# A change to a kernel

A Trainium2 kernel in Tile. Each change is traced through the code before it is run; then its result is given, and at the end why.

## The inputs

From the reference program:

~~~python
D_MODEL = 1024
BATCH = 1
SEQ = 256
DEPTH = 2
N_MIXERS = 2
N_ML_LAYERS = (DEPTH + 1) // 2
N_NSA_LAYERS = DEPTH // 2
RMS_EPS = 1e-6
LN_EPS = 1e-6
NEG_INF = -1e30
ML_INNER = 2 * D_MODEL
ML_HEADS = 4
ML_DH = ML_INNER // ML_HEADS
ML_CONV = 4
ML_QKV_BLK = 4
ML_NBLK = ML_INNER // ML_QKV_BLK
ML_CHUNK = 64
NSA_HEADS = 16
NSA_GROUPS = 4
NSA_HPG = NSA_HEADS // NSA_GROUPS
NSA_DK = 64
NSA_DV = 64
NSA_INNER = NSA_HEADS * NSA_DV
NSA_PROJ = NSA_HEADS * NSA_DK + 6 * NSA_GROUPS * NSA_DK + NSA_INNER + 3 * NSA_HEADS
ROPE_DIM = NSA_DK // 4
ROPE_THETA = 500000.0
CMP_BLOCK = 32
CMP_STRIDE = 16
CMP_HIDDEN = 2 * NSA_DK
SEL_BLOCK = 64
SEL_TOPK = 16
SEL_LOCAL = 2
SEL_FORCE = 1e9
SEL_Q_BLOCK = 16
WINDOW = 512
WIN_Q_BLOCK = 128
kernel_name = 'mlstm_nsa_interleaved_hybrid'
_drawn_inputs = setup_inputs
def setup_inputs(seed: int = 0) -> dict:
    key = jax.random.key(seed)
    ks = jax.random.split(key, 24)
    f32 = jnp.float32
    def nrm(k, shape, fan):
        return jax.random.normal(k, shape, f32) * fan ** -0.5
    def gain(k, shape):
        return 1.0 + 0.02 * jax.random.normal(k, shape, f32)
    def small(k, shape, s=0.02):
        return s * jax.random.normal(k, shape, f32)
    LM, LN = N_ML_LAYERS, N_NSA_LAYERS
    b_if = jnp.concatenate([small(ks[10], (LM, ML_HEADS), 0.1),
                            jnp.linspace(3.0, 6.0, ML_HEADS, dtype=f32)[None, :]
                            + small(ks[11], (LM, ML_HEADS), 0.01)], axis=-1)
    return {
        'x': jax.random.normal(ks[0], (BATCH, SEQ, D_MODEL), f32),
        'ml_norm': gain(ks[1], (LM, D_MODEL)),
        'ml_w_in': nrm(ks[2], (LM, D_MODEL, 2 * ML_INNER), D_MODEL),
        'ml_conv_w': nrm(ks[3], (LM, ML_CONV, ML_INNER), ML_CONV),
        'ml_conv_b': small(ks[4], (LM, ML_INNER)),
        'ml_w_q': nrm(ks[5], (LM, ML_NBLK, ML_QKV_BLK, ML_QKV_BLK), ML_QKV_BLK),
        'ml_w_k': nrm(ks[6], (LM, ML_NBLK, ML_QKV_BLK, ML_QKV_BLK), ML_QKV_BLK),
        'ml_w_v': nrm(ks[7], (LM, ML_NBLK, ML_QKV_BLK, ML_QKV_BLK), ML_QKV_BLK),
        'ml_w_if': nrm(ks[8], (LM, 3 * ML_INNER, 2 * ML_HEADS), 3 * ML_INNER),
        'ml_b_if': b_if,
        'ml_ln_w': gain(ks[12], (LM, ML_INNER)),
        'ml_skip': gain(ks[13], (LM, ML_INNER)),
        'ml_w_out': nrm(ks[14], (LM, ML_INNER, D_MODEL), ML_INNER),
        'nsa_norm': gain(ks[15], (LN, D_MODEL)),
        'nsa_w_in': nrm(ks[16], (LN, D_MODEL, NSA_PROJ), D_MODEL),
        'nsa_b_gate': small(ks[17], (LN, 3 * NSA_HEADS)),
        'nsa_cmp_pe': small(ks[18], (LN, 2, CMP_BLOCK, NSA_DK), 0.1),
        'nsa_cmp_w1': nrm(ks[19], (LN, 2, CMP_BLOCK * NSA_DK, CMP_HIDDEN), CMP_BLOCK * NSA_DK),
        'nsa_cmp_w2': nrm(ks[20], (LN, 2, CMP_HIDDEN, NSA_DK), CMP_HIDDEN),
        'nsa_w_out': nrm(ks[21], (LN, NSA_INNER, D_MODEL), NSA_INNER),
        'final_norm': gain(ks[22], (D_MODEL,)),
    }
def setup_inputs(seed=0):
    import zlib
    import numpy as np
    out = dict(_drawn_inputs(seed))
    spreads = {}
    factors = {'ml_conv_b': 3.558,
     'ml_ln_w': 5.882,
     'ml_skip': 8.0,
     'nsa_norm': 8.0,
     'nsa_b_gate': 22.888,
     'nsa_cmp_pe': 4.072,
     'final_norm': 8.0}
    for name, (base, spread) in spreads.items():
        noise = np.random.default_rng([zlib.crc32(name.encode()), seed]).standard_normal(out[name].shape)
        drawn = base * np.exp(spread * noise) if base else spread * noise
        out[name] = __import__('jax').numpy.asarray(drawn.astype(out[name].dtype))
    for name, factor in factors.items():
        out[name] = (out[name] * factor).astype(out[name].dtype)
    return out
~~~

## The kernel

This version passes the check below.

~~~python
from contextlib import ExitStack
import numpy as np
import concourse.bass as bass
import concourse.tile as tile
from concourse import mybir
from concourse._compat import with_exitstack
F32 = mybir.dt.float32
F32R = mybir.dt.float32r
AF = mybir.ActivationFunctionType
OP = mybir.AluOpType
AX = mybir.AxisListType
PSUM = bass.MemoryType.PSUM
P = 128
S = 256
D = 1024
KT = D // P
NH = 4
DH = 512
H2 = 16
G = 4
NEG = -1e30
F4 = 8
M2 = 6
SC = 6
LOOK = 2
PSB = {"ps": 2, "pt": 2, "px": 2, "acc0": 1, "acc1": 1}
WH = 4
WR = 4
PB = 5
PV = 5
KQ = 1
AHEAD = 3
ZT = 3
WARM = 8
ON_POOL = [(i, 1) for i in list(range(24)) + list(range(24, 48, 2))]
_C = {}
def _cols(table, items):
    o = 0
    for name, n in items:
        table[name] = (o, o + n)
        o += n
    return o
NC_C = _cols(_C, [
    ("bm", 32), ("selg", 64), ("maskt", P), ("mask2", 2 * P),
    ("ones", 2), ("cos", 16), ("sin", 16), ("cmask", 32), ("cany", 2), ("hmask", 4), ("oh", 512),
])
_A = {}
NC_A = _cols(_A, [
    ("wqk", 128), ("wv", 64), ("wkrep", 256), ("convw", 64), ("convb", 16), ("lnw", 16),
    ("skip", 16), ("bif", 2),
])
_B = {}
NC_B = _cols(_B, [("g", 8), ("pe", 32), ("w2k", P), ("w2v", 64), ("bg", 48)])
def constants():
    c = np.zeros((P, NC_C), np.float32)
    p = np.arange(P)
    def put(name, a):
        lo, hi = _C[name]
        c[:a.shape[0], lo:hi] = a.reshape(a.shape[0], hi - lo)
    put("bm", p[:, None] // 4 == np.arange(32)[None, :])
    selg = np.zeros((P, 2, 32))
    for j in range(4):
        for h in range(4):
            selg[32 * j + h, 0, h] = 1.0
            selg[32 * j + 4 + h, 1, h] = 1.0
    put("selg", selg)
    oh = np.zeros((64, 4, P))
    for h in range(4):
        oh[h, h] = oh[32 + h, h] = 1.0
    put("oh", oh)
    put("maskt", np.where(p[:, None] > p[None, :], NEG, 0.0))
    m = np.where(p[None, :] > p[:, None], NEG, 0.0)
    put("mask2", np.concatenate([0.0 * m, m], 1))
    put("ones", np.ones((P, 2)))
    pos = np.arange(S, dtype=np.float32)
    inv = np.float32(500000.0) ** (-np.arange(0, 16, 2, dtype=np.float32) / np.float32(16))
    ang = pos[:, None] * inv[None, :].astype(np.float32)
    tok = lambda a: a.reshape(2, P, -1).transpose(1, 0, 2)
    put("cos", tok(np.cos(ang)))
    put("sin", tok(np.sin(ang)))
    cc = np.arange(16)
    ok = (cc[None, :] * 16 + 31 <= np.arange(S)[:, None]) & (cc[None, :] < 15)
    put("cmask", tok(np.where(ok, 0.0, NEG)))
    put("cany", tok(ok.any(1, keepdims=True).astype(np.float32)))
    put("hmask", (p // 64 * 2 + p // 16 % 2)[:, None] == np.arange(4)[None, :])
    return c
def prep(x, ml_norm, ml_w_in, ml_conv_w, ml_conv_b, ml_w_q, ml_w_k, ml_w_v, ml_w_if, ml_b_if,
         ml_ln_w, ml_skip, ml_w_out, nsa_norm, nsa_w_in, nsa_b_gate, nsa_cmp_pe, nsa_cmp_w1,
         nsa_cmp_w2, nsa_w_out, final_norm):
    o = {}
    f = np.float32
    o["x"] = x[0]
    o["cst"] = constants()
    a = np.zeros((P, NC_A), f)
    def put(dst, tab, name, v):
        lo, hi = tab[name]
        dst[:v.shape[0], lo:hi] = v.reshape(v.shape[0], hi - lo)
    own = lambda w: w[0].reshape(16, 32, 4, 4).transpose(1, 3, 0, 2).reshape(P, 16, 4)
    put(a, _A, "wqk", np.concatenate([own(ml_w_q), own(ml_w_k)], 2))
    put(a, _A, "wv", own(ml_w_v))
    wk = ml_w_k[0].reshape(16, 32, 16).transpose(1, 0, 2)
    put(a, _A, "wkrep", np.repeat(wk[:, None], 4, 1).reshape(P, 256))
    chan = lambda v: v.reshape(-1, P).T
    put(a, _A, "convw", ml_conv_w[0].reshape(4, 16, P).transpose(2, 0, 1))
    put(a, _A, "convb", chan(ml_conv_b[0]))
    put(a, _A, "lnw", chan(ml_ln_w[0]))
    put(a, _A, "skip", chan(ml_skip[0]))
    o["pk0"] = np.concatenate([np.eye(P, dtype=f), chan(ml_norm[0])], 1)
    put(a, _A, "bif", ml_b_if[0].reshape(2, 4).T)
    o["pka"] = a
    wif = np.repeat(ml_w_if[0].reshape(3, 16, 32, 1, 4, 8), 4, 3).transpose(0, 2, 3, 1, 4, 5).reshape(3, P, 16, 4, 8)
    o["wif"] = np.concatenate([np.stack([wif[0], wif[1]], 2).reshape(P, 1024), wif[2].reshape(P, 512)], 1)
    o["wi1"] = ml_w_in[0].reshape(KT, P, 16, 256).transpose(2, 1, 0, 3).reshape(16 * P, 2048)
    o["wo1"] = ml_w_out[0].reshape(4, 4, P, 2, 512).transpose(3, 0, 2, 1, 4).reshape(8 * P, 2048)
    w = nsa_w_in[0]
    q, kc, vc, ks, vs, kw, vw, z, gl = np.split(w, np.cumsum([1024] + [256] * 6 + [1024]).tolist(), 1)
    def units(m):
        n = m.shape[1]
        return m.reshape(2, 4, P, n).transpose(0, 2, 1, 3).reshape(2 * P, 4 * n)
    cat = lambda *t: np.concatenate(t, 1)
    o["wi2"] = np.concatenate([units(cat(kc, vc)), units(cat(ks, kw)), units(q[:, :512]), units(q[:, 512:])], 0)
    o["wi2v"] = np.concatenate([units(cat(vs, gl[:, :24])), units(cat(vw, gl[:, 24:]))], 0)
    o["wi2z"] = z.reshape(KT, P, 4, 256).transpose(2, 1, 0, 3).reshape(4 * P, 2048)
    o["wo2"] = nsa_w_out[0].reshape(2, 4, P, 2, 512).transpose(3, 0, 2, 1, 4).reshape(4 * P, 2048)
    o["cw1"] = nsa_cmp_w1[0].reshape(2, 16, P, P).transpose(2, 0, 1, 3).reshape(P, 4096)
    b = np.zeros((P, NC_B), f)
    put(b, _B, "g", chan(nsa_norm[0]))
    put(b, _B, "pe", nsa_cmp_pe[0].reshape(2, 16, P).transpose(2, 0, 1))
    put(b, _B, "w2k", cat(nsa_cmp_w2[0, 0], nsa_cmp_w2[0, 0]))
    put(b, _B, "w2v", nsa_cmp_w2[0, 1])
    put(b, _B, "bg", np.repeat(nsa_b_gate[0][None], P, 0))
    o["pkb"] = b
    o["fng"] = np.repeat(final_norm[None], P, 0)
    return {k: np.ascontiguousarray(v) for k, v in o.items()}
@with_exitstack
def trunk(ctx, tc, a, out, dbg=None):
    nc = tc.nc
    dbg = dbg or {}
    sb = ctx.enter_context(tc.tile_pool(name="sb", bufs=1))
    layer = [ExitStack()]
    pool = [layer[0].enter_context(tc.tile_pool(name="s1", bufs=1))]
    pp = ctx.enter_context(tc.tile_pool(name="pp", bufs=1, space=PSUM))
    uid = [0]
    def tile_of(pl, shape, dt=F32, tag=None, bufs=1, name=None):
        uid[0] += 1
        n = f"{name or tag}_{uid[0]}"
        return pl.tile(shape, dt, tag=tag or n, bufs=bufs, name=n)
    def T(*x, **k):
        return tile_of(pool[0], *x, **k)
    def TS(*x, **k):
        return tile_of(sb, *x, **k)
    def PS(shape=(P, 512), tag="ps", name="ps"):
        uid[0] += 1
        return pp.tile(list(shape), F32, tag=tag, bufs=PSB[tag], name=f"{name}_{uid[0]}")
    f32 = lambda t: t.bitcast(F32)
    V, A, GP, PE = nc.vector, nc.scalar, nc.gpsimd, nc.tensor
    def split(hi, lo, src):
        A.activation(hi, src, AF.Copy)
        V.tensor_tensor(lo, src, f32(hi), op=OP.subtract)
    pk0 = TS([P, P + KT], name="pk0")
    nc.scalar.dma_start(pk0, a["pk0"])
    xt = [TS([P, 2, 512], name="x") for _ in range(2)]
    load_x = lambda n: nc.sync.dma_start(xt[n], a["x"][:, n * 512:(n + 1) * 512].rearrange("(t p) c -> p t c", p=P))
    load_x(0)
    x_cols = lambda tb, kt: xt[kt // 4][:, tb, (kt % 4) * P:(kt % 4 + 1) * P]
    n_res = _C["oh"][0]
    cst = TS([P, n_res], name="cst")
    pka = T([P, NC_A], name="pka")
    wifs = [T([P, 16, n // 128, 8], tag="f4", bufs=F4, name="wif") for n in (1024, 512)]
    pkb = TS([P, NC_B], name="pkb")
    C = lambda n: cst[:, _C[n][0]:_C[n][1]]
    CA = lambda n: pka[:, _A[n][0]:_A[n][1]]
    CB = lambda n: pkb[:, _B[n][0]:_B[n][1]]
    ident = pk0[:, 0:P]
    gain1 = pk0[:, P:]
    def load_unit(src, row, nk, nn):
        hk = nk // 2
        halves = []
        for i in range(2):
            raw = TS([P, hk, nn], tag="wr", bufs=WR)
            if (len(loaded), i) == (0, 1):
                load_x(1)
            nc.sync.dma_start(raw.rearrange("p k n -> p (k n)"), src[row * P:(row + 1) * P, i * hk * nn:(i + 1) * hk * nn])
            hi = TS([P, hk, nn], F32R, tag="wh", bufs=WH)
            lo = TS([P, hk, nn], F32R, tag="wl", bufs=WH)
            if (len(loaded), i) in ON_POOL:
                A.activation(hi, raw, AF.Copy)
                GP.tensor_tensor(lo, raw, f32(hi), op=OP.subtract)
            else:
                split(hi, lo, raw)
            halves.append((hi, lo))
        return halves
    plan = [(a["wi1"], i, KT, 256) for i in range(16)] + [(a["wo1"], i, 4, 512) for i in range(8)]
    plan += [(a["wi2"], i, 4, 512) for i in (2, 3, 4, 5)] + [(a["wi2v"], i, 4, 280) for i in range(4)]
    plan += [(a["wi2"], i, 4, 512) for i in (0, 1, 6, 7)] + [(a["wi2z"], i, KT, 256) for i in range(4)]
    plan += [(a["wo2"], i, 4, 512) for i in (0, 2, 1, 3)]
    loaded = []
    used = [0]
    def ahead(n):
        while len(loaded) < min(n, len(plan)):
            loaded.append(load_unit(*plan[len(loaded)]))
    def next_unit(src, row_, nn):
        i = used[0]
        used[0] += 1
        assert plan[i][0] is src and plan[i][1] == row_ and plan[i][3] == nn, (i, row_, nn)
        ahead(i + 1 + LOOK)
        return loaded[i]
    warm = TS([P, P], name="warm")
    GP.memset(warm, 0.0)
    idle = PS((P, P), tag="acc1")
    for _ in range(WARM):
        PE.matmul(idle, warm, warm, start=True, stop=True)
    mhalf = TS([P, 8], name="mhalf")
    GP.memset(mhalf, -0.5)
    def rstd_of(ms, n, name):
        k = ms.shape[1]
        me = T([P, k], name=name + "me")
        V.tensor_scalar(me, ms, 1.0 / n, 1e-6, op0=OP.mult, op1=OP.add)
        r = T([P, k], name=name)
        GP.tensor_tensor(r, me, mhalf[:, 0:k], op=OP.pow)
        return r
    ahead(2)
    nc.sync.dma_start(pka, a["pka"])
    nc.sync.dma_start(cst, a["cst"][:, 0:n_res])
    for t, o_, n in zip(wifs, (0, 1024), (1024, 512)):
        nc.sync.dma_start(t.rearrange("p a b c -> p (a b c)"), a["wif"][:, o_:o_ + n])
    def transposed_half(half, src, gain):
        kts = range(half * KT // 2, (half + 1) * KT // 2)
        pss = [PS((P, 2, S), tag=t) for t in ("ps", "pt")]
        at = lambda kt: pss[kt // 2 % 2][:, kt % 2, :]
        for tb in range(2):
            for kt in kts:
                PE.transpose(at(kt)[:, tb * P:(tb + 1) * P], src(tb, kt), ident)
        for kt in kts:
            A.activation(hh[:, kt, :], at(kt), AF.Copy, scale=gain[:, kt:kt + 1])
            V.scalar_tensor_tensor(hl[:, kt, :], at(kt), gain[:, kt:kt + 1], f32(hh[:, kt, :]),
                                   op0=OP.mult, op1=OP.subtract)
    def new_h():
        return [TS([P, KT, S], F32R, tag="hT", bufs=2) for _ in range(2)]
    hh, hl = new_h()
    for half in range(2):
        transposed_half(half, x_cols, gain1)
    def squares(ss, n, tb):
        junk = T([P, 512], tag="sq", bufs=1, name="junk")
        A.activation(junk, xt[n][:, tb, :], AF.Square, accum_out=ss[:, tb, n:n + 1])
    def token_scale(ss, name):
        ms = T([P, 2], name=name + "ms")
        V.tensor_reduce(ms, ss, axis=AX.X, op=OP.add)
        return rstd_of(ms, D, name)
    onesq = TS([P, P], name="onesq")
    GP.memset(onesq, 1.0)
    def token_rows(r, bank, **place):
        dg = T([P, 2, P], name="dg", **place)
        ps = PS((P, S), tag=bank)
        for tb in range(2):
            V.tensor_scalar(dg[:, tb, :], ident, r[:, tb:tb + 1], None, op0=OP.mult)
            PE.matmul(ps[:, tb * P:(tb + 1) * P], onesq, dg[:, tb, :], start=True, stop=True)
        return ps, dg
    ss1 = T([P, 2, 2], name="ss1")
    for n in range(2):
        for tb in range(2):
            squares(ss1, n, tb)
    r1 = token_scale(ss1, "r1")
    rb1 = T([P, S], name="rb1")
    V.tensor_copy(rb1, token_rows(r1, "acc1")[0])
    rb1h = T([P, S], name="rb1h")
    V.tensor_scalar(rb1h, rb1, 0.5, None, op0=OP.mult)
    spread = lambda r: r[:, None, :].to_broadcast([P, 2, S])
    bm = C("bm")[:, None, :, None].to_broadcast([P, 4, 32, 4])
    def blockdiag(src, dt, tag):
        t = T([P, 4, 32, 4], dt, tag="m2", bufs=M2)
        GP.tensor_tensor(t, src[:, :, None, :].to_broadcast([P, 4, 32, 4]), bm, op=OP.mult)
        return t.rearrange("p c n j -> p c (n j)")
    def project_channels(src, row, evac):
        halves = next_unit(src, row, 256)
        ps = PS((P, 2, S), tag="px")
        for k in range(KT):
            for c in range(2):
                hi, lo = halves[k // 4]
                wh, wl = hi[:, k % 4, c * P:(c + 1) * P], lo[:, k % 4, c * P:(c + 1) * P]
                mm = lambda l, r, **kw: PE.matmul(ps[:, c, :], l, r, skip_group_check=True, **kw)
                mm(wh, hh[:, k, :], start=k == 0 and c == 0, stop=False)
                mm(wh, hl[:, k, :], start=False, stop=False)
                mm(wl, hh[:, k, :], start=False, stop=k == KT - 1)
        evac(ps)
    gps = PS((P, S), tag="acc0")
    xcs, vs1, scs = [], [], []
    convw = CA("convw").rearrange("p (t c) -> p t c", t=4)
    for h in range(NH):
        xin = T([P, 4, S + 3], tag="xin", bufs=2)
        GP.memset(xin[:, :, 0:3], 0.0)
        for u in range(2):
            project_channels(a["wi1"], 2 * h + u,
                             lambda ps, u=u: V.tensor_tensor(xin[:, 2 * u:2 * u + 2, 3:], ps, spread(rb1), op=OP.mult))
        if h == 0:
            wqk = CA("wqk").rearrange("p (c i) -> p c i", c=16)
            wv = CA("wv").rearrange("p (c i) -> p c i", c=16)
            atmp = T([P, 16, 4, 4], tag="f4", bufs=F4, name="atmp")
            V.tensor_tensor(atmp, CA("wkrep").rearrange("p (c i j) -> p c i j", c=16, i=4),
                            wqk[:, :, 0:4, None].to_broadcast([P, 16, 4, 4]), op=OP.mult)
            AT = T([P, 16, 4], name="AT")
            V.tensor_reduce(AT, atmp.rearrange("p c i j -> p c j i"), axis=AX.X, op=OP.add)
            ATh = T([P, 16, 4], F32R, name="ATh")
            ATl = T([P, 16, 4], F32R, name="ATl")
            split(ATh, ATl, AT)
            weff = []
            for wgt, wif, nq in ((wqk, wifs[0], 2), (wv, wifs[1], 1)):
                tmp = T([P, 16, nq * 4, 8], tag="f4", bufs=F4, name="wtmp")
                V.tensor_tensor(tmp, wif, wgt[:, :, :, None].to_broadcast([P, 16, nq * 4, 8]), op=OP.mult)
                we = T([P, 16, 32], tag="m2", bufs=M2, name="weff")
                GP.memset(we, 0.0)
                V.tensor_reduce(we[:, :, 0:8], tmp.rearrange("p c i g -> p c g i"), axis=AX.X, op=OP.add)
                weff.append(we)
        bdh = blockdiag(ATh[:, 4 * h:4 * h + 4, :].bitcast(F32), F32R, "bdh")
        bdl = blockdiag(ATl[:, 4 * h:4 * h + 4, :].bitcast(F32), F32R, "bdl")
        bdv = blockdiag(wv[:, 4 * h:4 * h + 4, :], F32, "bdv")
        xc = T([P, 4, S], tag="f4", bufs=F4, name="xc")
        for c in range(4):
            ct = 4 * h + c
            V.tensor_scalar(xc[:, c, :], xin[:, c, 0:S], convw[:, 0, ct:ct + 1], CA("convb")[:, ct:ct + 1],
                            op0=OP.mult, op1=OP.add)
            for tap in range(1, 4):
                V.scalar_tensor_tensor(xc[:, c, :], xin[:, c, tap:tap + S], convw[:, tap, ct:ct + 1],
                                       xc[:, c, :], op0=OP.mult, op1=OP.add)
        A.activation(xc, xc, AF.Silu)
        xch = T([P, 4, S], F32R, tag="r4", bufs=8)
        xcl = T([P, 4, S], F32R, tag="r4", bufs=8)
        split(xch, xcl, xc)
        qh = T([P, 4, S], F32R, tag="r4", bufs=8)
        ql = T([P, 4, S], F32R, tag="r4", bufs=8)
        q32 = T([P, 4, P], tag="q32", bufs=1)
        for c2 in range(2):
            ps = PS((P, 2, S))
            for c in range(2):
                k = 2 * c2 + c
                PE.matmul(ps[:, c, :], bdh[:, k, :], xch[:, k, :], start=True, stop=False)
                PE.matmul(ps[:, c, :], bdh[:, k, :], xcl[:, k, :], start=False, stop=False)
                PE.matmul(ps[:, c, :], bdl[:, k, :], xch[:, k, :], start=False, stop=True)
            split(qh[:, 2 * c2:2 * c2 + 2, :], ql[:, 2 * c2:2 * c2 + 2, :], ps)
            A.activation(q32[:, 2 * c2:2 * c2 + 2, :], ps[:, :, P:S], AF.Copy)
        v = T([P, 2, DH], tag="f4", bufs=F4, name="v")
        for tb in range(2):
            ps = PS(tag="pt")
            for c in range(4):
                PE.matmul(ps[:, c * P:(c + 1) * P], xin[:, c, 3 + tb * P:3 + (tb + 1) * P], bdv[:, c, :],
                          start=True, stop=True)
            A.activation(v[:, tb, :], ps, AF.Copy)
        ps = PS()
        for c in range(4):
            for t, (l, r) in enumerate(((xch, qh), (xch, ql), (xcl, qh))):
                PE.matmul(ps[:, 0:S], l[:, c, 0:P], r[:, c, :], start=c == 0 and t == 0, stop=False,
                          skip_group_check=True)
            PE.matmul(ps[:, S:384], xc[:, c, P:S], q32[:, c, :], start=False, stop=c == 3, skip_group_check=True)
        sc = T([P, 384], tag="sc", bufs=SC)
        A.activation(sc, ps[:, 0:384], AF.Copy, scale=DH ** -0.5)
        for t, src in enumerate((xc, xin)):
            for c in range(4):
                rhs = src[:, c, :] if t == 0 else src[:, c, 3:]
                PE.matmul(gps[32 * c:32 * c + 32, :], weff[t][:, 4 * h + c, :], rhs,
                          start=h == 0 and t == 0, stop=h == NH - 1 and t == 1)
        xcs.append(xc)
        vs1.append(v)
        scs.append(sc)
    ident_r = TS([P, P], F32R, name="ident_r")
    V.tensor_copy(ident_r, ident)
    maskt_r = T([P, 2, P], F32R, name="maskt_r")
    V.tensor_copy(maskt_r, C("maskt")[:, None, :].to_broadcast([P, 2, P]))
    causal = C("mask2")
    graw = TS([P, S], name="graw")
    A.activation(graw, gps, AF.Copy)
    gr = PS((P, 2, S))
    selg = C("selg").rearrange("p (t m) -> p t m", t=2)
    for t in range(2):
        PE.matmul(gr[0:32, t, :], selg[:, t, :], graw, start=True, stop=True)
    rows = T([NH, 4, S], name="rows")
    gmn = T([64, 512], name="gmn")
    row = lambda i: rows[:, i, :]
    GP.memset(gmn, 0.0)
    gm, zrow = gmn[:, 0:S], gmn[0:NH, S:512]
    negm = T([64, 384], F32R, tag="sc", bufs=SC, name="negm")
    GP.memset(f32(negm), 0.0)
    bif = CA("bif")
    ip, fp = gr[0:NH, 0, :], gr[0:NH, 1, :]
    t1 = row(0)
    fb = row(2)
    V.tensor_scalar(fb, fp, bif[0:NH, 1:2], None, op0=OP.add)
    V.scalar_tensor_tensor(t1, fb, -1.0, fb, op0=OP.mult, op1=OP.min)
    A.activation(t1, t1, AF.Exp)
    A.activation(t1, t1, AF.Ln, bias=1.0)
    mn = row(1)
    V.tensor_scalar(mn, fb, 0.0, None, op0=OP.min)
    V.tensor_tensor(mn, mn, t1, op=OP.subtract)
    Fc = row(2)
    V.tensor_tensor_scan(Fc, mn, zrow, 0.0, OP.add, OP.add)
    V.scalar_tensor_tensor(gm[0:NH, :], ip, bif[0:NH, 0:1], Fc, op0=OP.add, op1=OP.subtract)
    Mr = row(3)
    V.tensor_tensor_scan(Mr, gm[0:NH, :], zrow, 0.0, OP.max, OP.max)
    A.activation(negm[0:NH, 0:S], Mr, AF.Copy, scale=-1.0)
    V.scalar_tensor_tensor(negm[32:32 + NH, 0:S], Mr, -1.0, f32(negm[0:NH, 0:S]), op0=OP.mult, op1=OP.subtract)
    for i in (0, 32):
        A.activation(negm[i:i + NH, S:384], f32(negm[i:i + NH, P:S]), AF.Copy)
    m_ = row(0)
    V.tensor_tensor(m_, Fc, Mr, op=OP.add)
    A.activation(gm[32:32 + NH, :], m_, AF.Exp, scale=-1.0)
    gcol = T([P, 2, 64], name="gcol")
    ps = PS((P, 2, 64))
    for tb in range(2):
        PE.transpose(ps[:, tb, :], gm[:, tb * P:(tb + 1) * P], ident[0:64, 0:64])
    V.tensor_copy(gcol, ps)
    oh_ = T([64, 4, P], tag="m2", bufs=M2, name="oh_")
    nc.scalar.dma_start(oh_.rearrange("p h m -> p (h m)"), a["cst"][0:64, n_res:])
    oh = T([64, 4, P], F32R, tag="m2", bufs=M2, name="oh")
    GP.tensor_copy(oh, oh_)
    hns = []
    for h in range(NH):
        wbd = PS()
        wb = wbd[:, 0:384]
        PE.matmul(wb, oh[:, h, :], negm, start=True, stop=False)
        PE.matmul(wbd.rearrange("p (a b) -> p a b", b=P)[:, 0:3:2, :], ident_r, maskt_r, start=False, stop=True)
        w = T([P, 384], tag="sc", bufs=SC)
        A.activation(w[:, 0:S], wb[:, 0:S], AF.Exp, bias=gcol[:, 0, h:h + 1])
        A.activation(w[:, S:384], wb[:, S:384], AF.Exp, bias=gcol[:, 1, h:h + 1])
        V.tensor_tensor(w, w, scs[h], op=OP.mult)
        den = wbd[:, 384:388].rearrange("p (t n) -> p t n", t=2)
        num = [PS(tag=t) for t in (("pt", "pt"), ("acc0", "acc1"))[h % 2]]
        for tb in range(2):
            blocks = ((0, w[:, 0:P]),) if tb == 0 else ((0, w[:, P:S]), (1, w[:, S:384]))
            for i, (jb, l) in enumerate(blocks):
                kw = dict(start=i == 0, stop=i == len(blocks) - 1)
                PE.matmul(den[:, tb, :], l, C("ones"), **kw)
            for i, (jb, l) in enumerate(blocks):
                kw = dict(start=i == 0, stop=i == len(blocks) - 1)
                PE.matmul(num[tb], l, vs1[h][:, jb, :], **kw)
        sm = lambda n, k=2: T([P, k], name=n, tag="sm" + n, bufs=2)
        r = sm("r")
        emn = gcol[:, :, 32 + h]
        V.scalar_tensor_tensor(r, den[:, :, 0], -1.0, emn, op0=OP.mult, op1=OP.max)
        V.tensor_tensor(r, den[:, :, 0], r, op=OP.max)
        V.reciprocal(r, r)
        mv = T([P, 2, 2], name="mv", tag="smmv", bufs=2)
        for tb in range(2):
            st = sm("st", 6)
            V.bn_stats(st, num[tb])
            V.bn_aggr(mv[:, tb, :], st)
        t = sm("t")
        V.tensor_tensor(t, r, r, op=OP.mult)
        V.tensor_tensor(t, t, mv[:, :, 1], op=OP.mult)
        V.tensor_scalar(t, t, 1e-6, None, op0=OP.add)
        GP.tensor_tensor(t, t, mhalf[:, 0:2], op=OP.pow)
        s = sm("s")
        V.tensor_tensor(s, r, t, op=OP.mult)
        nb = sm("nb")
        V.scalar_tensor_tensor(nb, mv[:, :, 0], -1.0, s, op0=OP.mult, op1=OP.mult)
        hn = T([P, 2, DH], tag="f4", bufs=F4, name="hn")
        for tb in range(2):
            A.activation(hn[:, tb, :], num[tb], AF.Identity, scale=s[:, tb:tb + 1], bias=nb[:, tb:tb + 1])
        hns.append(hn)
        GP.tensor_tensor(xcs[h], xcs[h], CA("skip")[:, 4 * h:4 * h + 4, None].to_broadcast([P, 4, S]), op=OP.mult)
    lnw = CA("lnw")
    ys = []
    for h in range(NH):
        z = T([P, 4, S], tag="zt", bufs=ZT, name="z")
        for u in range(2):
            def evac_z(ps, z=z[:, 2 * u:2 * u + 2, :]):
                V.tensor_tensor(z, ps, spread(rb1h), op=OP.mult)
                A.activation(ps, z, AF.Tanh)
                V.scalar_tensor_tensor(z, ps, 1.0, z, op0=OP.add, op1=OP.mult)
            project_channels(a["wi1"], 8 + 2 * h + u, evac_z)
        y = xcs[h]
        for c2 in range(2):
            ps = PS((P, 2, S))
            for c in range(2):
                for tb in range(2):
                    PE.transpose(ps[:, c, tb * P:(tb + 1) * P],
                                 hns[h][:, tb, (2 * c2 + c) * P:(2 * c2 + c + 1) * P], ident)
            for c in range(2):
                k = 2 * c2 + c
                V.scalar_tensor_tensor(y[:, k, :], ps[:, c, :], lnw[:, 4 * h + k:4 * h + k + 1], y[:, k, :],
                                       op0=OP.mult, op1=OP.add)
        V.tensor_tensor(y, y, z, op=OP.mult)
        yh = T([P, 4, S], F32R, tag="r4", bufs=8)
        yl = T([P, 4, S], F32R, tag="r4", bufs=8)
        split(yh, yl, y)
        ys.append((yh, yl))
    def out_project(src, nq, ys, each, order, tags, before=None, merged=False):
        accs, finish = {}, []
        for n, kq in order:
            if before:
                before(n, kq)
            if kq == 0:
                accs[n] = [[(slice(i * w, (i + 1) * w), PS((P, w), tag=t)) for i, t in enumerate(ts)]
                           for ts in tags[n] for w in (512 // len(ts),)]
            halves = next_unit(src, n * nq + kq, 512)
            yh, yl = ys[kq][:2]
            def block(tb, k, part, n=n, kq=kq, halves=halves, yh=yh, yl=yl):
                hi, lo = halves[k // 2]
                lh, ll = (t[:, k, tb * P:(tb + 1) * P] for t in (yh, yl))
                first, last = kq == 0 and k == 0, kq == nq - 1 and k == 3
                cols, acc = part
                three = [(lh, hi), (lh, lo), (ll, hi)]
                if last:
                    three = three[::-1]
                for i, (l, r) in enumerate(three):
                    PE.matmul(acc, l, r[:, k % 2, cols], start=first and i == 0, stop=last and i == 2)
            if kq < nq - 1:
                for k in range(4):
                    for tb in range(2):
                        for part in accs[n][tb]:
                            block(tb, k, part)
                continue
            if not merged:
                finish.clear()
            finish.append((n, block))
            if merged and len(finish) < 2:
                continue
            for tb in range(2):
                for n_, block_ in finish:
                    for k in range(2):
                        for part in accs[n_][tb]:
                            block_(tb, k, part)
                    for part in accs[n_][tb]:
                        for k in range(2, 4):
                            block_(tb, k, part)
                        cols, acc = part
                        V.tensor_tensor(xt[n_][:, tb, cols], acc, xt[n_][:, tb, cols], op=OP.add)
                        each(n_, tb, cols)
    ss2 = TS([P, 2, 2], name="ss2")
    def after_block(n, tb, cols):
        squares(ss2, n, tb)
    nc.sync.dma_start(pkb, a["pkb"])
    gain2 = CB("g")
    def before_unit(n, kq):
        nonlocal hh, hl
        if (n, kq) == (1, 1):
            hh, hl = new_h()
            transposed_half(0, x_cols, gain2)
    out_project(a["wo1"], 4, ys, after_block, [(n, kq) for n in range(2) for kq in range(4)],
                [(("acc0",), ("acc1",))] * 2, before_unit)
    if "x1" in dbg:
        for tb in range(2):
            for n in range(2):
                nc.sync.dma_start(dbg["x1"][tb * P:(tb + 1) * P, n * 512:(n + 1) * 512], xt[n][:, tb, :])
        return
    layer[0].close()
    pool[0] = ctx.enter_context(tc.tile_pool(name="s2", bufs=1))
    transposed_half(1, x_cols, gain2)
    r2 = token_scale(ss2, "r2")
    r8 = T([P, 2], name="r8")
    V.tensor_scalar(r8, r2, 0.125, None, op0=OP.mult)
    ps, dg = token_rows(r2, "acc0", tag="p0", bufs=PB)
    rb = T([P, S], tag="p0", bufs=PB, name="rb")
    V.tensor_copy(rb, ps)
    rbh = T([P, S], name="rbh")
    V.tensor_scalar(rbh, ps, 0.5, None, op0=OP.mult)
    rp = T([P, 2], name="rp")
    V.tensor_tensor(dg, rb.rearrange("p (s r) -> p r s", r=2), ident[:, None, :].to_broadcast([P, 2, P]), op=OP.mult)
    V.tensor_reduce(rp, dg, axis=AX.X, op=OP.add)
    def project_tokens(units, nn, tokens, evac, tags=("px", "px")):
        ps = [PS(tag=t) for t in tags]
        for i, (src, r_) in enumerate(units):
            halves = next_unit(src, r_, nn)
            for k in range(4):
                kt = 4 * i + k
                hi, lo = halves[k // 2]
                for t in range(2):
                    lh, ll = tokens(hh, kt, t), tokens(hl, kt, t)
                    o_ = ps[t][:, 0:nn]
                    PE.matmul(o_, lh, hi[:, k % 2, :], start=kt == 0, stop=False)
                    PE.matmul(o_, lh, lo[:, k % 2, :], start=False, stop=False)
                    PE.matmul(o_, ll, hi[:, k % 2, :], start=False, stop=kt == KT - 1)
        for t in range(2):
            evac(t, ps[t][:, 0:nn])
    blocks = lambda h_, kt, t: h_[:, kt, t * P:(t + 1) * P]
    parity = lambda h_, kt, t: h_[:, kt, :].rearrange("p (s r) -> p r s", r=2)[:, t, :]
    cosv = C("cos").rearrange("p (t f) -> p t f", t=2)
    sinv = C("sin").rearrange("p (t f) -> p t f", t=2)
    def rope(t, tb, out=None):
        n = 8
        cb = cosv[:, tb, None, :].to_broadcast([P, n, 8])
        sn = sinv[:, tb, None, :].to_broadcast([P, n, 8])
        u = T([P, 4, n, 8], tag="rope", bufs=1)
        t1, t2 = t[:, :, 0:8], t[:, :, 8:16]
        GP.tensor_tensor(u[:, 0], t1, cb, op=OP.mult)
        GP.tensor_tensor(u[:, 1], t2, sn, op=OP.mult)
        GP.tensor_tensor(u[:, 2], t2, cb, op=OP.mult)
        GP.tensor_tensor(u[:, 3], t1, sn, op=OP.mult)
        if out is None:
            GP.tensor_tensor(t1, u[:, 0], u[:, 1], op=OP.subtract)
            GP.tensor_tensor(t2, u[:, 2], u[:, 3], op=OP.add)
        else:
            d = lambda i: u[:, i, :, None, :].to_broadcast([P, n, 2, 8])
            GP.tensor_tensor(out[:, :, :, 0:8], d(0), d(1), op=OP.subtract)
            GP.tensor_tensor(out[:, :, :, 8:16], d(2), d(3), op=OP.add)
    ka = [T([P, 4, S], F32R, tag="ka", bufs=4, name="ka") for _ in range(2)]
    kb = [T([P, 4, S], F32R, tag="ka", bufs=4, name="kb") for _ in range(2)]
    def evac_k(tb, ps):
        kr = T([P, 8, 2, 64], tag="khl", bufs=2, name="kr")
        A.activation(kr, ps.rearrange("p (h d) -> p h d", h=8)[:, :, None, :].to_broadcast([P, 8, 2, 64]), AF.Copy,
                     scale=r2[:, tb:tb + 1])
        rope(kr[:, :, 0, :], tb, kr)
        for hc in range(2):
            pt = PS((P, 4, P), tag="pt")
            for j in range(4):
                g, br = 2 * hc + j // 2, j % 2
                PE.transpose(pt[:, j, :], kr[:, 4 * br + g, :, :].rearrange("p r d -> p (r d)"), ident)
            sl = slice(tb * P, (tb + 1) * P)
            split(ka[hc][:, :, sl], kb[hc][:, :, sl], pt)
    project_tokens([(a["wi2"], 2), (a["wi2"], 3)], 512, blocks, evac_k)
    qts, qus = [], []
    def queries(hc):
        qt = [T([P, 4, S], F32R, tag="qt", bufs=4, name="qt") for _ in range(2)]
        qu = T([P, 4, S], tag="qu", bufs=2, name="qu")
        def evac_q(tb, ps):
            qr = T([P, 8, 64], tag="kq", bufs=KQ, name="qr")
            A.activation(qr.rearrange("p h d -> p (h d)"), ps, AF.Copy, scale=r8[:, tb:tb + 1])
            pt = PS((P, 4, P), tag="pt")
            for m in range(4):
                PE.transpose(pt[:, m, :], qr[:, 2 * m:2 * m + 2, :].rearrange("p r d -> p (r d)"), ident)
            A.activation(qu[:, :, tb * P:(tb + 1) * P], pt, AF.Copy)
            rope(qr, tb)
            qs = T([P, 8, 2, 64], F32R, tag="khl", bufs=2, name="qs")
            A.activation(qs[:, :, 0, :], qr, AF.Copy)
            V.tensor_tensor(qs[:, :, 1, :], qr, f32(qs[:, :, 0, :]), op=OP.subtract)
            for g2 in range(2):
                pt = PS((P, 4, P), tag="pt").bitcast(F32R)
                for k in range(4):
                    PE.transpose(pt[:, k, :], qs[:, 4 * g2 + k, :, :].rearrange("p r d -> p (r d)"), ident_r)
                if g2 == 0:
                    A.activation(qt[g2][:, :, tb * P:(tb + 1) * P], pt, AF.Copy)
                else:
                    V.tensor_copy(qt[g2][:, :, tb * P:(tb + 1) * P], pt)
        project_tokens([(a["wi2"], 4 + 2 * hc), (a["wi2"], 5 + 2 * hc)], 512, blocks, evac_q, tags=(("acc0", "acc1"), ("px", "px"))[hc])
        qts.extend(qt)
        qus.append(qu)
    gt = T([P, 2, 48], name="gt")
    gv = gt.rearrange("p t (h k) -> p t h k", k=3)
    def scores(g, c2):
        pr = {}
        sums = T([P, 2, 2, 2], tag="sums", bufs=4)
        for kk in range(2):
            for tb in range(2):
                w_ = P * (tb + 1)
                ps = PS((P, 2, S))
                o_ = ps[:, :, 0:w_]
                lq = qts[g][:, 2 * c2 + kk, tb * P:(tb + 1) * P]
                ks_ = slice(2 * (g % 2), 2 * (g % 2) + 2)
                PE.matmul(o_, lq, ka[g // 2][:, ks_, 0:w_], start=True, stop=False)
                PE.matmul(o_, lq, kb[g // 2][:, ks_, 0:w_], start=False, stop=True)
                nm = T([P, 2], tag="nm", bufs=4)
                p_ = T([P, 2, w_], tag=f"p{tb}", bufs=PB, name="p_")
                for br in range(2):
                    V.tensor_tensor_reduce(p_[:, br, :], ps[:, br, 0:w_], causal[:, S - w_:S], scale=-1.0, scalar=3e38,
                                           op0=OP.add, op1=OP.min, accum_out=nm[:, br:br + 1])
                    A.activation(p_[:, br, :], p_[:, br, :], AF.Exp, scale=-1.0, bias=nm[:, br:br + 1],
                                 accum_out=sums[:, kk, tb, br:br + 1])
                pr[kk, tb] = p_
        return pr, sums
    def gated(g, c2, pr_sums):
        pr, sums = pr_sums
        V.reciprocal(sums, sums)
        for (kk, tb), p_ in pr.items():
            for br in range(2):
                GP.tensor_scalar(p_[:, br, :], p_[:, br, :], sums[:, kk, tb, br:br + 1],
                                 gv[:, tb, 4 * g + 2 * c2 + kk, br + 1:br + 2], op0=OP.mult, op1=OP.mult)
        return pr
    def values(g, pr):
        two = g == G - 1
        ogs = [PS((P, 1, S), tag=f"acc{c2}") for c2 in range(2)] if two else [PS((P, 2, S), tag="acc0")]
        def gate(og, n, o):
            y = T([P, n, S], tag="y", name="y")
            V.tensor_tensor(y, og, zs[g][:, o:o + n, :], op=OP.mult)
            o += 2 * (g % 2)
            split(ys2[g // 2][0][:, o:o + n, :], ys2[g // 2][1][:, o:o + n, :], y)
        def compressed_part(og, c2, stop):
            for i in range(2):
                PE.matmul(og, vbd[i][:, g, 2 * c2:2 * c2 + 2, :].rearrange("p r d -> p (r d)"),
                          pct[g // 2][:, g % 2, :, :].rearrange("p t c -> p (t c)"),
                          start=False, stop=stop and i == 1, skip_group_check=True)
        for c2 in range(2):
            og = ogs[c2][:, 0, :] if two else ogs[0][:, c2, :]
            pt0 = [T([P, 2, S], tag="pv", bufs=PV, name="pt0") for _ in range(2)]
            pt1 = T([P, 2, 2, P], tag="pv", bufs=PV, name="pt1")
            for br in range(2):
                pt = PS((P, 2, S), tag="pt")
                for kk in range(2):
                    for tb in range(2):
                        PE.transpose(pt[:, kk, tb * P:(tb + 1) * P], pr[c2][kk, tb][:, br, 0:P], ident)
                if br == 0:
                    A.activation(pt0[br], pt, AF.Copy)
                else:
                    V.tensor_copy(pt0[br], pt)
            pt = PS((P, 2, 2, P), tag="pt")
            for br in range(2):
                for kk in range(2):
                    PE.transpose(pt[:, br, kk, :], pr[c2][kk, 1][:, br, P:S], ident)
            A.activation(pt1, pt, AF.Copy)
            for br in range(2):
                for r in range(2):
                    PE.matmul(og[64 * r:64 * r + 64, :], vv[:, 0, br, g, :], pt0[br][:, r, :],
                              start=(two or c2 == 0) and br == 0, stop=False, skip_group_check=True)
            for br in range(2):
                for r in range(2):
                    PE.matmul(og[64 * r:64 * r + 64, P:S], vv[:, 1, br, g, :], pt1[:, br, r, :],
                              start=False, stop=False, skip_group_check=True)
            if two:
                compressed_part(og, c2, True)
                gate(ogs[c2], 1, c2)
        if not two:
            for c2 in range(2):
                compressed_part(ogs[0][:, c2, :], c2, c2 == 1)
            gate(ogs[0], 2, 0)
    def silu_z(g):
        z = T([P, 2, S], tag="z", bufs=4, name="z2")
        def evac(ps):
            V.tensor_tensor(z, ps, spread(rbh), op=OP.mult)
            A.activation(ps, z, AF.Tanh)
            V.scalar_tensor_tensor(z, ps, 1.0, z, op0=OP.add, op1=OP.mult)
        project_channels(a["wi2z"], g, evac)
        zs.append(z)
    zs, pct = [], []
    pairs = [(g, c2) for g in range(G) for c2 in range(2)]
    pr = {}
    queries(0)
    for pair in pairs[:AHEAD]:
        pr[pair] = scores(*pair)
    vv = T([P, 2, 2, G, 64], name="vv")
    gl = T([P, 2, 48], name="gl")
    for br in range(2):
        def evac_v(tb, ps, br=br):
            A.activation(vv[:, tb, br, :, :].rearrange("p g d -> p (g d)"), ps[:, 0:256], AF.Copy, scale=r2[:, tb:tb + 1])
            V.tensor_scalar(gl[:, tb, 24 * br:24 * br + 24], ps[:, 256:280], r2[:, tb:tb + 1], None, op0=OP.mult)
        project_tokens([(a["wi2v"], 2 * br), (a["wi2v"], 2 * br + 1)], 280, blocks, evac_v,
                       tags=(("px", "px"), ("acc0", "acc1"))[br])
    V.tensor_tensor(gt, gl, CB("bg")[:, None, :].to_broadcast([P, 2, 48]), op=OP.add)
    A.activation(gt, gt, AF.Exp, scale=-1.0)
    V.tensor_scalar(gt, gt, 1.0, None, op0=OP.add)
    V.reciprocal(gt, gt)
    for pair in pairs[:AHEAD]:
        pr[pair] = gated(*pair, pr[pair])
    cs = T([P, 2, G, 2, 64], tag="khl", bufs=2, name="cs")
    project_tokens([(a["wi2"], 0), (a["wi2"], 1)], 512, parity,
                   lambda t, ps: A.activation(cs[:, :, :, t, :], ps.rearrange("p (v g d) -> p v g d", v=2, g=G), AF.Copy,
                                              scale=rp[:, t:t + 1]))
    w1t = []
    for kv in range(2):
        for hf in range(2):
            t = T([P, 8, P], tag="wa", bufs=4, name="cw1")
            nc.scalar.dma_start(t.rearrange("p a b -> p (a b)"), a["cw1"][:, kv * 2048 + hf * 1024:kv * 2048 + (hf + 1) * 1024])
            w1t.append(t)
    pe_ = CB("pe").rearrange("p (v l) -> p v l", v=2)
    hps = PS((P, P), tag="acc1")
    for kv in range(2):
        ps = PS((P, G, P), tag="pt")
        for g in range(G):
            PE.transpose(ps[:, g, :], cs[:, kv, g, :, :].rearrange("p r d -> p (r d)"), ident)
        f = T([P, 16, G, 16], tag="cf", name="fl")
        GP.memset(f, 0.0)
        for g in range(G):
            src = ps[:, g, 0:128].rearrange("p (c l) -> p l c", l=8)
            for lh_ in range(2):
                V.tensor_tensor(f[:, 8 * lh_:8 * lh_ + 8, g, 0:15], src[:, :, lh_:lh_ + 15],
                                pe_[:, kv, 8 * lh_:8 * lh_ + 8, None].to_broadcast([P, 8, 15]), op=OP.add)
        for lp in range(16):
            PE.matmul(hps[64 * kv:64 * kv + 64, :], f[:, lp, :, :].rearrange("p g c -> p (g c)"),
                      w1t[2 * kv + lp // 8][:, lp % 8, :], start=lp == 0, stop=lp == 15)
    h1 = T([P, P], tag="t1", bufs=3, name="h1")
    V.tensor_copy(h1, hps)
    he = T([P, P], tag="t1", bufs=3, name="he")
    A.activation(he, hps, AF.Exp, scale=-1.0)
    V.tensor_scalar(he, he, 1.0, None, op0=OP.add)
    V.reciprocal(he, he)
    V.tensor_tensor(h1, h1, he, op=OP.mult)
    h1T = T([P, P], tag="t1", bufs=3, name="h1T")
    ps = PS((P, P), tag="acc1")
    PE.transpose(ps, h1, ident)
    V.tensor_copy(h1T, ps)
    kcb = T([P, G, 2, 16], name="kcb")
    GP.memset(kcb, 0.0)
    ps = PS((P, G, 16), tag="acc1")
    PE.matmul(ps.rearrange("p g c -> p (g c)"), CB("w2k"), h1T[:, 0:64], start=True, stop=True)
    for r in range(2):
        V.tensor_copy(kcb[64 * r:64 * r + 64, :, r, :], ps[64 * r:64 * r + 64, :, :])
    h1r = T([P, G, 8, 16], tag="cf", name="h1r")
    V.tensor_copy(h1r, h1T[:, 64:128].rearrange("p (g c) -> p g c", g=G)[:, :, None, :].to_broadcast([P, G, 8, 16]))
    ps = PS((P, G, 64), tag="acc1")
    for g in range(G):
        PE.matmul(ps[:, g, :], h1r[:, g, :, :].rearrange("p h c -> p (h c)"), CB("w2v"), start=True, stop=True)
    vc = [T([P, G, 64], F32R, name="vc") for _ in range(2)]
    split(*vc, ps)
    vbd = [T([P, G, 4, 64], F32R, name="vbd") for _ in range(2)]
    for b_, v_ in zip(vbd, vc):
        GP.tensor_tensor(b_, f32(v_)[:, :, None, :].to_broadcast([P, G, 4, 64]),
                         C("hmask")[:, None, :, None].to_broadcast([P, G, 4, 64]), op=OP.mult)
    cmv = C("cmask").rearrange("p (t c) -> p t c", t=2)
    gc = T([P, 2, H2], name="gc")
    V.tensor_tensor(gc, gv[:, :, :, 0], C("cany")[:, :, None].to_broadcast([P, 2, H2]), op=OP.mult)
    def compressed(hc):
        pct.append(T([P, 2, 2, P], F32R, name="pct"))
        ps = PS((P, S), tag="acc1")
        for m in range(4):
            PE.matmul(ps[32 * m:32 * m + 32, :], kcb[:, 2 * hc + m // 2, :, :].rearrange("p r c -> p (r c)"),
                      qus[hc][:, m, :], start=True, stop=True)
        st = T([P, S], tag="p0", bufs=PB, name="st")
        A.activation(st, ps, AF.Copy)
        ps = PS((P, 2, 8, 16), tag="acc1")
        for tb in range(2):
            PE.transpose(ps[:, tb, :, :].rearrange("p h c -> p (h c)"), st[:, tb * P:(tb + 1) * P], ident)
        sh = [P, 2, 8, 16]
        pc = T(sh, tag="pc")
        V.tensor_tensor(pc, ps, cmv[:, :, None, :].to_broadcast(sh), op=OP.add)
        mx = T([P, 2, 8], tag="pcm")
        bx = mx[:, :, :, None].to_broadcast(sh)
        V.tensor_reduce(mx, pc, axis=AX.X, op=OP.max)
        V.tensor_tensor(pc, pc, bx, op=OP.subtract)
        A.activation(pc, pc, AF.Exp)
        V.tensor_reduce(mx, pc, axis=AX.X, op=OP.add)
        V.reciprocal(mx, mx)
        V.tensor_tensor(mx, mx, gc[:, :, 8 * hc:8 * hc + 8], op=OP.mult)
        V.tensor_tensor(pc, pc, bx, op=OP.mult)
        ph = T([P, 8, 2, 32], F32R, tag="cf", name="ph")
        pairs_ = pc.rearrange("p t (m r) c -> p (t m) (r c)", r=2)
        A.activation(ph[:, :, 0, :], pairs_, AF.Copy)
        V.tensor_tensor(ph[:, :, 1, :], pairs_, f32(ph[:, :, 0, :]), op=OP.subtract)
        pt = PS((P, 2, 2, P), tag="acc1").bitcast(F32R)
        for tb in range(2):
            for m in range(2):
                PE.transpose(pt[:, m, tb, :], ph[:, 4 * tb + 2 * m:4 * tb + 2 * m + 2, :, :].rearrange("p m q c -> p (m q c)"), ident_r)
        A.activation(pct[hc], pt, AF.Copy)
    compressed(0)
    queries(1)
    ys2 = [[T([P, 4, S], F32R, tag="wa", bufs=4, name="y2") for _ in range(2)] for _ in range(2)]
    n_ = AHEAD
    for g in range(G):
        if g == 1:
            compressed(1)
        silu_z(g)
        while n_ < min(8, 2 * g + 2 + AHEAD):
            pr[pairs[n_]] = gated(*pairs[n_], scores(*pairs[n_]))
            n_ += 1
        values(g, [pr[g, 0], pr[g, 1]])
    fng = T([P, 2, 512], tag="khl", bufs=2, name="fng")
    nc.scalar.dma_start(fng.rearrange("p n c -> p (n c)"), a["fng"])
    ss3 = T([P, 2, 2], name="ss3")
    xg = [T([P, 512], tag="p1", bufs=PB, name="xg") for _ in range(2)]
    def after_block2(n, tb, cols):
        x_ = xt[n][:, tb, :]
        junk = PS(tag="pt", name="junk")
        A.activation(junk, x_, AF.Square, scale=1 / 32, accum_out=ss3[:, tb, n:n + 1])
        part = lambda i: ss3[:, tb, i:i + 1]
        if n == 0:
            V.tensor_scalar(part(0), part(0), 1e-6, None, op0=OP.add)
            if tb == 0:
                GP.tensor_tensor(xg[tb], x_, fng[:, n, :], op=OP.mult)
            return
        if tb == 1:
            V.tensor_tensor(xg[tb], xt[0][:, tb, :], fng[:, 0, :], op=OP.mult)
        r3 = T([P, 1], name=f"r3{tb}")
        GP.tensor_tensor(part(1), part(1), part(0), op=OP.add)
        GP.tensor_tensor(r3, part(1), mhalf[:, 0:1], op=OP.pow)
        rows_ = slice(tb * P, (tb + 1) * P)
        o_ = T([P, 512], tag="p1", bufs=PB, name="o")
        A.activation(o_, xg[tb], AF.Copy, scale=r3)
        nc.scalar.dma_start(out[rows_, 0:512], o_)
        o_ = T([P, 512], tag="p1", bufs=PB, name="o")
        V.scalar_tensor_tensor(o_, x_, r3, fng[:, 1, :], op0=OP.mult, op1=OP.mult)
        nc.sync.dma_start(out[rows_, 512:1024], o_)
    out_project(a["wo2"], 2, ys2, after_block2, [(0, 0), (1, 0), (0, 1), (1, 1)], [(("px",), ("px",)), (("ps",), ("ps",))], merged=True)
_OUT = ((S, D), "float32")
def kernel(**inputs):
    import concourse.bacc as _bacc
    import concourse.tile as _tile
    from concourse import mybir as _mybir
    from concourse.bass_utils import run_bass_kernel_spmd as _run
    arrays = prep(**{k: np.asarray(v) for k, v in inputs.items()})
    nc = _bacc.Bacc("TRN2", target_bir_lowering=False, num_devices=1)
    args = {}
    feed = {}
    for name, v in arrays.items():
        feed[f"in_{name}_dram"] = v
        args[name] = nc.dram_tensor(f"in_{name}_dram", v.shape, _mybir.dt.from_np(v.dtype), kind="ExternalInput").ap()
    out = nc.dram_tensor("out_0_dram", _OUT[0], _mybir.dt.from_np(np.dtype(_OUT[1])), kind="ExternalOutput").ap()
    with _tile.TileContext(nc, schedule_with_timeline_sim=True) as tc:
        trunk(tc, args, out)
    r = _run(nc, [feed], core_ids=[0])
    return np.asarray(r.results[0]["out_0_dram"]).reshape(1, S, D)
~~~

## The check

Each version is built for the chip and then run in the instruction-level simulator with its race detector on. The run must end, and the outputs must be finite and agree with the reference within bounds. A version can fail by a data race, a semaphore race, a deadlock, NaN or inf, wrong values, a read of memory that it has not written, or a refusal by the build. The simulator fills memory that was never written with NaN and refuses most reads of bytes that still belong to an earlier tile. Tile gives a tile its slot at its first write; tiles of one tag take their slots in the order in which the code first writes them, while other ready work may be reordered; a deadlock over slots is found when the kernel is built.

## Change 1, to the kernel above

~~~diff
--- before.py
+++ after.py
@@ -29,7 +29,10 @@
 PB = 5
 PV = 5
 KQ = 1
-AHEAD = 3
+AHEAD = 2
+MORE = 3
+CG = 1
+ZF = 1
 ZT = 3
 WARM = 8
 ON_POOL = [(i, 1) for i in list(range(24)) + list(range(24, 48, 2))]
@@ -61,8 +64,9 @@
     selg = np.zeros((P, 2, 32))
     for j in range(4):
         for h in range(4):
-            selg[32 * j + h, 0, h] = 1.0
-            selg[32 * j + 4 + h, 1, h] = 1.0
+            for i in range(2):
+                selg[32 * j + 8 * i + h, 0, h] = 1.0
+                selg[32 * j + 8 * i + 4 + h, 1, h] = 1.0
     put("selg", selg)
     oh = np.zeros((64, 4, P))
     for h in range(4):
@@ -307,9 +311,12 @@
             for wgt, wif, nq in ((wqk, wifs[0], 2), (wv, wifs[1], 1)):
                 tmp = T([P, 16, nq * 4, 8], tag="f4", bufs=F4, name="wtmp")
                 V.tensor_tensor(tmp, wif, wgt[:, :, :, None].to_broadcast([P, 16, nq * 4, 8]), op=OP.mult)
-                we = T([P, 16, 32], tag="m2", bufs=M2, name="weff")
-                GP.memset(we, 0.0)
-                V.tensor_reduce(we[:, :, 0:8], tmp.rearrange("p c i g -> p c g i"), axis=AX.X, op=OP.add)
+                we = T([P, 16, 32], F32R if nq == 2 else F32, tag="m2", bufs=M2, name="weff")
+                GP.memset(f32(we), 0.0)
+                ws = T([P, 16, 8], name="ws") if nq == 2 else we[:, :, 0:8]
+                V.tensor_reduce(ws, tmp.rearrange("p c i g -> p c g i"), axis=AX.X, op=OP.add)
+                if nq == 2:
+                    split(we[:, :, 0:8], we[:, :, 8:16], ws)
                 weff.append(we)
         bdh = blockdiag(ATh[:, 4 * h:4 * h + 4, :].bitcast(F32), F32R, "bdh")
         bdl = blockdiag(ATl[:, 4 * h:4 * h + 4, :].bitcast(F32), F32R, "bdl")
@@ -353,11 +360,11 @@
             PE.matmul(ps[:, S:384], xc[:, c, P:S], q32[:, c, :], start=False, stop=c == 3, skip_group_check=True)
         sc = T([P, 384], tag="sc", bufs=SC)
         A.activation(sc, ps[:, 0:384], AF.Copy, scale=DH ** -0.5)
-        for t, src in enumerate((xc, xin)):
+        for t, src in enumerate((xch, xcl, xin)):
             for c in range(4):
-                rhs = src[:, c, :] if t == 0 else src[:, c, 3:]
-                PE.matmul(gps[32 * c:32 * c + 32, :], weff[t][:, 4 * h + c, :], rhs,
-                          start=h == 0 and t == 0, stop=h == NH - 1 and t == 1)
+                rhs = src[:, c, :] if t < 2 else src[:, c, 3:]
+                PE.matmul(gps[32 * c:32 * c + 32, :], weff[t // 2][:, 4 * h + c, :], rhs,
+                          start=h == 0 and t == 0, stop=h == NH - 1 and t == 2)
         xcs.append(xc)
         vs1.append(v)
         scs.append(sc)
@@ -413,6 +420,9 @@
     GP.tensor_copy(oh, oh_)
     hns = []
     for h in range(NH):
+        vsp = [T([P, 2, DH], F32R, tag="r4", bufs=8, name="vsp") for _ in range(2)]
+        A.activation(vsp[0], vs1[h], AF.Copy)
+        V.tensor_tensor(vsp[1], vs1[h], f32(vsp[0]), op=OP.subtract)
         wbd = PS()
         wb = wbd[:, 0:384]
         PE.matmul(wb, oh[:, h, :], negm, start=True, stop=False)
@@ -421,16 +431,18 @@
         A.activation(w[:, 0:S], wb[:, 0:S], AF.Exp, bias=gcol[:, 0, h:h + 1])
         A.activation(w[:, S:384], wb[:, S:384], AF.Exp, bias=gcol[:, 1, h:h + 1])
         V.tensor_tensor(w, w, scs[h], op=OP.mult)
+        ws = [T([P, 384], F32R, tag="sc", bufs=SC) for _ in range(2)]
+        split(*ws, w)
         den = wbd[:, 384:388].rearrange("p (t n) -> p t n", t=2)
         num = [PS(tag=t) for t in (("pt", "pt"), ("acc0", "acc1"))[h % 2]]
         for tb in range(2):
-            blocks = ((0, w[:, 0:P]),) if tb == 0 else ((0, w[:, P:S]), (1, w[:, S:384]))
-            for i, (jb, l) in enumerate(blocks):
-                kw = dict(start=i == 0, stop=i == len(blocks) - 1)
-                PE.matmul(den[:, tb, :], l, C("ones"), **kw)
-            for i, (jb, l) in enumerate(blocks):
-                kw = dict(start=i == 0, stop=i == len(blocks) - 1)
-                PE.matmul(num[tb], l, vs1[h][:, jb, :], **kw)
+            blocks = ((0, 0),) if tb == 0 else ((0, P), (1, S))
+            for i, (jb, o) in enumerate(blocks):
+                PE.matmul(den[:, tb, :], w[:, o:o + P], C("ones"), start=i == 0, stop=i == len(blocks) - 1)
+            three = [(jb, o, i, j) for jb, o in blocks for i, j in ((0, 0), (0, 1), (1, 0))]
+            for t in three:
+                jb, o, i, j = t
+                PE.matmul(num[tb], ws[i][:, o:o + P], vsp[j][:, jb, :], start=t == three[0], stop=t == three[-1])
         sm = lambda n, k=2: T([P, k], name=n, tag="sm" + n, bufs=2)
         r = sm("r")
         emn = gcol[:, :, 32 + h]
@@ -831,12 +843,15 @@
     ys2 = [[T([P, 4, S], F32R, tag="wa", bufs=4, name="y2") for _ in range(2)] for _ in range(2)]
     n_ = AHEAD
     for g in range(G):
-        if g == 1:
+        if g == CG:
             compressed(1)
-        silu_z(g)
-        while n_ < min(8, 2 * g + 2 + AHEAD):
+        if ZF:
+            silu_z(g)
+        while n_ < min(8, 2 * g + 2 + MORE):
             pr[pairs[n_]] = gated(*pairs[n_], scores(*pairs[n_]))
             n_ += 1
+        if not ZF:
+            silu_z(g)
         values(g, [pr[g, 0], pr[g, 1]])
     fng = T([P, 2, 512], tag="khl", bufs=2, name="fng")
     nc.scalar.dma_start(fng.rearrange("p n c -> p (n c)"), a["fng"])
~~~

### Trace

1. The diff in order.
 - Constants: `AHEAD` 3 to 2, with new `MORE = 3`, `CG = 1`, `ZF = 1`. `SC = 6`, `M2 = 6`, `PSB` and `PB = 5` stay as they are.
 - `selg`: ones also at rows 32j+8+h and 32j+12+h.
 - `weff`: the first becomes F32R (tag `m2`), its sums go to a new tile `ws` [P,16,8], and `split` fills columns 0:8 and 8:16.
 - Gate matmuls: sources `(xch, xcl, xin)` into `gps`, index `weff[t // 2]`.
 - Head loop: two `vsp` tiles per head (tag `r4`, 8 slots), two `ws` tiles per head (tag `sc`, `SC` slots), and F32R numerator matmuls into `num`. `den` still reads `w`.
 - Last loop: `CG`, `ZF`, `MORE` steer order.

2. `selg` and `weff`. Do the sums stay right? Output row 32c+i for i in 0..7 takes hi columns from xch+xcl, and rows 8..15 take lo columns. `weff[1]` keeps zeros in 8:32, so xin adds to 0..7 only. `selg[...,0,h]` collects rows 32j+h and 32j+8+h, and `[...,1,h]` collects 32j+4+h and 32j+12+h. So hi and lo are both summed for each gate. `row + 8*1 + 4 + 3 = 15` stays inside each 32-row group. All 32 columns are written by `GP.memset(f32(we), 0.0)` before `split`. The values close.

3. Gate group flags. For each column block c the first write has `start` at h=0, t=0 and the last has `stop` at h=3, t=2. Each c owns its own 32-partition quadrant, and the Trainium skill's PSUM page gives a zero region of bank × written quadrants, so the starts do not clear one another. One thing is new: F32R operands with a 32-column output at partition 32c. The PSUM page mentions that float32r matmuls force col_grp; the Trainium skill does not say whether such an output position is refused. This stays an open risk and no finding.

4. `r4`. Each head of the first loop writes xch, xcl, qh, ql, so four heads give 16 tiles over 8 slots. The new reads of xch and xcl in the gate matmuls end with that head's matmuls. In the second loop the eight `vsp` tiles replace those one by one, each [P,2,512], 4 KiB, the same size as [P,4,256]. Later yh and yl need `vsp` tiles released by the numerator matmuls, which come earlier in code. No cycle arises from this tag alone.

5. `sc`, slot by slot. Writers in code order: first loop `sc = T([P, 384], tag="sc", bufs=SC)` for h=0..3, giving sc0..sc3 (slots 1 to 4). Then `negm = T([64, 384], F32R, tag="sc", ...)` takes slot 5. Head 0's `w` takes slot 6. Now `ws = [T([P, 384], F32R, tag="sc", bufs=SC) for _ in range(2)]` asks for two more: hi, then lo.

6. Can hi be placed? `V.tensor_tensor(w, w, scs[h], op=OP.mult)` is the last read of sc0, and it comes before `split(*ws, w)`. sc0 is released and hi takes its slot. Live now: sc1, sc2, sc3, negm, w0, hi0. That is six of six.

7. Can lo be placed? `split` writes it by `V.tensor_tensor(lo, src, f32(hi), op=OP.subtract)`, with src = w0.
 - w0 and hi0 are operands of that very instruction, so neither can be released before it. hi0 also feeds the numerator matmuls.
 - sc1 is read only by head 1's multiply into w1. w1 carries tag `sc` and is first written after lo0, so it cannot go ahead. sc2 and sc3 are held likewise through w2 and w3.
 - That leaves negm.

8. Can negm be released early, since `PE.matmul(wb, oh[:, h, :], negm, ...)` needs no `sc` slot? Its four matmul readers write wbd0..wbd3 in tag `ps`, which has two slots.
 - wbd0 is read by the Exps, written by `den` matmuls (which use w0, not ws), and read by the `r` lines. All of these can finish without lo0, so wbd0 can free its slot.
 - wbd1 can hold the other, and its Exps write w1, which is behind lo0, so wbd1 stays.
 - wbd2 can take wbd0's slot, and its Exps need w2, which is also behind.
 - wbd3 then has no `ps` slot, so head 3's matmul reading negm never issues.
 negm therefore stays live. The seventh tile of tag `sc` waits on six others, each of which waits on it.

9. Does the old code show why six sufficed? Before, at head 0: sc0..sc3, negm, w0 filled six, and w1 took sc0's slot or a later freed one. At most four `sc` tiles, negm and w were needed at once. The edited body raises the head 0 peak to seven (three remaining scs, negm, w, hi, lo). Head 1 would need six, so only head 0 exceeds the count, but it is the first one met.

10. Remaining places. The numerator order for tb=1 has six products, start on the first and stop on the last, over offsets P and S: `ws[i][:, S:S+P]` ends at 384, in bounds. Both members of `vsp` are written before those matmuls. `AHEAD = 2` lowers the `p0` demand before `compressed(0)`; `MORE = 3` brings g=0 to five pairs, so pair (1,0) is written after `st` in tag `p0`, whose reader, the transpose, does not depend on it. Space grows by 512 B for the reduce tile.

11. Weighing. The slot cycle in tag `sc` at head 0 holds for every order the scheduler may choose, since each release was followed to a reader behind lo0. The F32R column position of step 3 is only a possible refusal. Forecast: the build reports a deadlock over slots when ws lo of head 0 asks for its place.

Verdict before the run: it deadlocks (chance of passing: 4 in 100).

### Result

The version deadlocked.

~~~text
DeadlockException: Deadlock detected!
Tile sc_193_1137 (needed by I-1139, InstTensorTensor from kernel.py::163) is waiting for a slot of tag 'sc' of pool 's1' (bufs=6); all of that tag's slots are held by negm_183_1099, sc_114_631, sc_145_852, sc_176_1073, sc_191_1132, sc_192_1136.
Tile ps_238_1288 (needed by I-1289, InstMatmult from kernel.py::428) is waiting for a slot of tag 'ps' of pool 'pp' (bufs=2); all of that tag's slots are held by ps_206_1182, ps_222_1235.
Tile z_309_1781 (needed by I-1843, InstTensorTensor from kernel.py::477) is waiting for a slot of tag 'zt' of pool 's1' (bufs=3); all of that tag's slots are held by z_252_1337, z_271_1485, z_290_1633.
Tile wh_332_1935 (needed by I-1937, InstActivation from kernel.py::162) is waiting for a slot of tag 'wh' of pool 'sb' (bufs=4); all of that tag's slots are held by wh_311_1784, wh_314_1790, wh_318_1848, wh_321_1854.
Tile wr_343_2005 (needed by I-2006, InstDMACopy from kernel.py::187) is waiting for a slot of tag 'wr' of pool 'sb' (bufs=4); all of that tag's slots are held by wr_331_1933, wr_334_1939, wr_337_1969, wr_340_1975.
If the tiles on a line above must be live at the same time, raise bufs= for their tag or give some of them another tag.
  line 897, in kernel: with _tile.TileContext(nc, schedule_with_timeline_sim=True) as tc:
~~~

## Why change 1 failed

Another version passed the same check. Against the failing version (the hunks that bear on the fault; 6 others are left out):

~~~diff
--- before.py
+++ after.py
@@ -20,22 +20,26 @@
 G = 4
 NEG = -1e30
 F4 = 8
-M2 = 6
-SC = 6
+M2 = 7
+VA = 2
+V_POOL = (0, 2)
+SC = 8
 LOOK = 2
 PSB = {"ps": 2, "pt": 2, "px": 2, "acc0": 1, "acc1": 1}
 WH = 4
 WR = 4
 PB = 5
-PV = 5
-KQ = 1
+PV = 4
+KQ = 2
 AHEAD = 2
-MORE = 3
+MORE = 4
 CG = 1
 ZF = 1
 ZT = 3
 WARM = 8
-ON_POOL = [(i, 1) for i in list(range(24)) + list(range(24, 48, 2))]
+NOT_POOL = (11,)
+BOTH = (14, 15, 16, 17)
+ON_POOL = [(i, 1) for i in list(range(24)) + list(range(24, 48, 2)) if i not in NOT_POOL] + [(i, 0) for i in BOTH]
 _C = {}
 def _cols(table, items):
     o = 0
~~~

The message names `sc_193_1137`, needed by an InstTensorTensor, as the tile with no slot: it is the `lo` of head 0's `ws`, written in `split(*ws, w)`. Tag `sc` has six slots. Code order of first writes is four `sc` tiles, `negm`, head 0's `w`, then `ws` hi and `ws` lo: eight tiles. Only the first `sc` has had its last read by then, in `V.tensor_tensor(w, w, scs[h], op=OP.mult)`, so seven must be live together.

The six holders match: `negm`, three `sc` tiles, and likely `w` as `sc_191_1132` and hi as `sc_192_1136`. `w` and hi are inputs of the waiting subtraction. The other three `sc` tiles are read only against later `w` tiles, which queue behind lo in the same tag. `negm` is held by the later heads' `PE.matmul(wb, oh[:, h, :], negm, ...)`: the second line shows a `ps` tile, likely head 3's `wbd`, waiting on two held `ps` slots. The `zt`, `wh` and `wr` lines are later work, likely stalled behind this.

That a tag's tiles take their slots in code order is stated under The check; a slot frees only after the last access to its tile. The repair's `SC = 8` supplies the seventh slot and one spare; it cures the cycle.

On a chip. The build stops while the instructions are being ordered, so no program exists and nothing reaches a chip.

The trace in hindsight. Steps 5 to 8 decided it, and the message confirms their six holders and the `ps` wait of step 8.

Step 9's counts hold as well: before the change the four `sc` tiles, `negm` and `w` make six, and head 1 would need two remaining `sc` tiles, `negm`, `w`, hi and lo, provided head 0's three are released. 

The doubt of step 3 about F32R output at partition 32c is not settled by the result, since the build stopped on slots.

To carry over. When a change adds tiles to an existing tag inside a loop, count the tiles of that tag live at the added tile's first write, including operands of that write and earlier tiles whose readers come later in the same tag, and compare with `bufs`.
